# A change to a kernel

A Trainium2 kernel in Tile. Each change is traced through the code before it is run; then its result is given, and at the end why.

## The inputs

From the reference program:

~~~python
D_MODEL = 1024
BATCH = 1
SEQ = 256
DEPTH = 1
GRID_W = 64
CTX_LEN = 256
RET_HEADS = 8
RET_QK_DIM = 128
RET_V_DIM = 256
RET_QK = RET_HEADS * RET_QK_DIM
RET_V = RET_HEADS * RET_V_DIM
RET_CHUNK = 128
ROPE_BASE = 10000.0
CONV_DIM = D_MODEL
CONV_WIDTH = 31
N_BRANCHES = 2
N_GROUPS = 4
EXPERTS_PER_GROUP = 8
N_EXPERTS = N_GROUPS * EXPERTS_PER_GROUP
EXPERT_TOP_K = 2
EXPERT_FF = 512
LN_EPS = 1e-5
ALPHA = (2.0 * DEPTH) ** 0.25
BETA = (8.0 * DEPTH) ** -0.25
Q_OFF = 0
K_OFF = Q_OFF + RET_QK
V_OFF = K_OFF + RET_QK
G_OFF = V_OFF + RET_V
GLU_OFF = G_OFF + RET_V
GATE_OFF = GLU_OFF + 2 * CONV_DIM
IN_COLS = GATE_OFF + N_BRANCHES * D_MODEL
kernel_name = 'hybrid_retention_conformer_hmoe_block'
~~~

The reference program's inputs, by name, type and shape:

~~~text
x: float32 [1, 256, 1024]
c: float32 [1, 1024]
ctx: float32 [1, 256, 1024]
c_ctx: float32 [1024]
w_ada: float32 [1, 1024, 6144]
b_ada: float32 [1, 6144]
w_in: float32 [1, 1024, 10240]
b_in: float32 [1, 10240]
ret_decay_fwd: float32 [1, 8]
ret_decay_bwd: float32 [1, 8]
w_ret_out: float32 [1, 2048, 1024]
conv_dw: float32 [1, 31, 1024]
conv_dw_b: float32 [1, 1024]
conv_ln_g: float32 [1, 1024]
conv_ln_b: float32 [1, 1024]
w_conv_out: float32 [1, 1024, 1024]
b_conv_out: float32 [1, 1024]
w_mix_out: float32 [1, 1024, 1024]
b_mix_out: float32 [1, 1024]
ln1_g: float32 [1, 1024]
ln1_b: float32 [1, 1024]
w_router_grp: float32 [1, 1024, 4]
b_router_grp: float32 [1, 4]
w_router_exp: float32 [1, 1024, 32]
b_router_exp: float32 [1, 32]
w_exp_gate: float32 [1, 32, 1024, 512]
w_exp_up: float32 [1, 32, 1024, 512]
w_exp_down: float32 [1, 32, 512, 1024]
ln2_g: float32 [1, 1024]
ln2_b: float32 [1, 1024]
~~~

## The kernel

This version passes the check below. Parts that the changes do not touch are left out, as marked.

~~~python
import numpy as np
from contextlib import ExitStack
import concourse.bass as bass
import concourse.tile as tile
from concourse import mybir
from concourse._compat import with_exitstack
F32 = mybir.dt.float32
BF16 = mybir.dt.bfloat16
F32R = mybir.dt.float32r
I32 = mybir.dt.int32
AF = mybir.ActivationFunctionType
ALU = mybir.AluOpType
AX = mybir.AxisListType
PSUM = bass.MemoryType.PSUM
D = 1024
NT = 256
P = 128
K_OFF, V_OFF, G_OFF, GLU_OFF, GATE_OFF = 1024, 2048, 4096, 6144, 8192
TAPS = 31
PAD = 15
NE = 32
CAP = 64
# ... lines 23 to 38 left out
BUFS = {"W8": 4, "Q8": 3, "X8": 4, "Y8": 6, "U8": 4, "T1": 5, "b2": 2}
@with_exitstack
def tile_block(ctx, tc, a, out):
    nc = tc.nc
    V, S, G, T = nc.vector, nc.scalar, nc.gpsimd, nc.tensor
    sb = ctx.enter_context(tc.tile_pool(name="sb", bufs=1))
# ... lines 45 to 50 left out
    def big(tag, shape, name, dt=F32):
        return sb.tile(shape, dt, tag=tag, name=name, bufs=BUFS[tag])
    def row1(name, shape=(P, NT)):
        return sb.tile(list(shape), F32, tag="T1", name=name, bufs=BUFS["T1"])
    def small(shape, name, dt=F32):
        return sb.tile([P] + list(shape), dt, name=name)
# ... lines 57 to 60 left out
    def load(dst, src):
        nc.sync.dma_start(dst, src)
# ... lines 63 to 65 left out
        nc.sync.dma_start(dst, bass.AP(tensor=src.tensor, offset=src.offset, ap=[[0, P], [1, n]]))
    def bc(ap, shape):
        return ap.to_broadcast([P] + list(shape))
# ... lines 69 to 72 left out
    def load_rows(w, r0, c0, name, tag="W8"):
# ... lines 74 to 77 left out
        T.matmul(ps, st[0], mv[0], start=start, stop=False)
        T.matmul(ps, st[0], mv[1], start=False, stop=False)
        T.matmul(ps, st[1], mv[0], start=False, stop=stop)
    def keep_clock(n):
        ps = misc(f"clk{len(clk)}")
        clk.append(ps)
        for _ in range(n):
            T.matmul(ps[:, 0:P], ident, onef, start=True, stop=True)
    clk = []
    def proj_t(ps, wq, act, nk=8):
# ... lines 88 to 90 left out
    def rstd_ops(dst, var, ve, t, scale=1.0):
# ... lines 92 to 94 left out
        for _ in range(3):
# ... lines 96 to 111 left out
        V.tensor_scalar(ve, var, EPS, None, op0=ALU.add)
# ... lines 113 to 117 left out
        V.scalar_tensor_tensor(dst, t, 1.5, dst, op0=ALU.add, op1=ALU.mult)
# ... lines 119 to 121 left out
    class Slice:
        def __init__(self, src, name):
            self.src, self.name, self.q = src, name, None
        def emit(self):
            if self.q is not None:
                return
            src = self.src()
# ... lines 129 to 133 left out
    def lazy(fn, *args):
        box = []
        def get():
            if not box:
                box.append(fn(*args))
            return box[0]
# ... lines 140 to 143 left out
        for _ in range(min(n, len(conv_ops))):
# ... lines 145 to 171 left out
    ident = sb.tile([P, P], F32, name="ident")
    G.iota(ident, pattern=[[1, P]], base=0, channel_multiplier=-1, allow_small_or_imprecise_dtypes=True)
    tri = sb.tile([P, P], BF16, name="tri")
    V.tensor_scalar(tri, ident, 0.0, None, op0=ALU.is_gt)
    V.tensor_scalar(ident, ident, 0.0, None, op0=ALU.is_equal)
    V.scalar_tensor_tensor(tri, ident, float(BIG), tri, op0=ALU.mult, op1=ALU.add)
# ... lines 178 to 180 left out
    V.tensor_scalar(oner, ident, 0.0, 1.0, op0=ALU.mult, op1=ALU.add)
    onef = oner.bitcast(F32)
    zero = sb.tile([1, P], F32R, name="zero")
    V.tensor_scalar(zero, onef[0:1], 0.0, None, op0=ALU.mult)
    slot = sb.tile([P, CAP], F32, name="slot")
    G.iota(slot, pattern=[[1, CAP]], base=BIG, channel_multiplier=0, allow_small_or_imprecise_dtypes=True)
    before = sb.tile([P, 8, 8], F32, name="before")
    G.iota(before, pattern=[[-1, 8], [1, 8]], base=0, channel_multiplier=0, allow_small_or_imprecise_dtypes=True)
    V.tensor_scalar(before, before, 0.0, None, op0=ALU.is_gt)
    enum = sb.tile([P, NE], F32, name="enum")
    G.iota(enum, pattern=[[1, NE]], base=0, channel_multiplier=0, allow_small_or_imprecise_dtypes=True)
    zp = sb.tile([P, 8, NT + 2 * PAD], F32, tag="zp", name="zp", bufs=1)
# ... lines 193 to 198 left out
    for i, nm in enumerate(("ret_decay_fwd", "ret_decay_bwd")):
# ... lines 200 to 202 left out
        S.activation(l1, l1, AF.Exp, scale=-1.0)
        V.tensor_scalar(l2, l1, 1.0, None, op0=ALU.add)
# ... lines 205 to 210 left out
        V.scalar_tensor_tensor(lg, lgx, 0.0, l1, op0=ALU.min, op1=ALU.subtract)
# ... lines 212 to 220 left out
        ps = misc("pps")
# ... lines 222 to 228 left out
        for i, nm in enumerate(("conv_dw_b", "conv_ln_g", "conv_ln_b", "b_conv_out")):
# ... lines 230 to 266 left out
        ps, w = adas[cb], adas["w", cb, r]
# ... lines 268 to 273 left out
    def ada_mod(cb):
        row = adas["r", cb]
        pt = misc(f"adt{cb}", (P, 4, P))
# ... lines 277 to 288 left out
        ps = misc("pps2")
# ... lines 290 to 296 left out
        ps = misc("pbs")
        T.transpose(ps[:, 0:80], brow, ident[:80, :80])
        V.tensor_copy(bcol, ps[:, 0:80])
        ps = misc("pts", (P, 8, 32))
# ... lines 301 to 322 left out
    def conv_pair(c0):
# ... lines 324 to 328 left out
        def tap_(j, ct):
            dst = ac[ct] if j else zp[:, ct, 0:NT]
# ... lines 331 to 339 left out
    def load_glu(hb, r):
        t = big("W8", [P, 4, 512], f"wz{hb}_{r}")
        for h in range(2):
            c0 = GLU_OFF + D * h + 256 * hb
# ... lines 344 to 347 left out
    def glu(hb):
        ws = gws[hb] = [lazy(load_glu, hb, r) for r in range(2)]
        box = {}
        def mm(kq, q, between=None):
# ... lines 352 to 355 left out
            for i in range(2):
                for h in range(2):
                    if between and (i, h) in between:
                        between[(i, h)]()
                    cs = slice(256 * h + P * i, 256 * h + P * i + P)
# ... lines 361 to 389 left out
        for _ in range(n):
# ... lines 391 to 437 left out
    rope = sb.tile([P, 2, NT], F32, tag="rope", name="rope", bufs=1)
# ... lines 439 to 447 left out
    def rope_out(dst, ps, bcl, name):
        t = row1(name)
        S.activation(dst, ps, AF.Identity, bias=bcol[:, bcl:bcl + 1])
        S.activation(t[0:64], ps[64:128], AF.Identity, bias=bcol[64:128, bcl:bcl + 1])
        S.activation(t[64:128], ps[0:64], AF.Identity, bias=bcol[0:64, bcl:bcl + 1])
        V.tensor_mul(dst, dst, rope[:, 0])
        V.tensor_mul(t, t, rope[:, 1])
        V.tensor_add(dst, dst, t)
    def proj_k(h):
# ... lines 457 to 460 left out
        def mm(q):
            if hh == 0:
                qks[p] = big("X8", [P, 2, 3, NT], f"qk{p}")
# ... lines 464 to 466 left out
        def post():
            rope_out(qks[p][:, hh, 0], box["ps"][:, 0], 8 + h, f"rk{h}")
            S.activation(qks[p][:, hh, 1], box["ps"][:, 1], AF.Identity, bias=bcol[:, 8 + h:9 + h])
# ... lines 470 to 485 left out
    def proj_n(c0, acts, emit, name, ntap):
        ws = [lazy(load_rows, w_in, 512 * r, c0, f"{name}w{r}") for r in range(2)]
        box = {}
        def mm(kq, wq):
            if kq == 0:
                i = 2 * (len(nbias) % 2)
                nbias.append(name)
                box["b"] = slab[:, i:i + 2].rearrange("p i n -> p (i n)")
                bcast(box["b"], a["b_in"][0, c0:c0 + 512], 512)
                box["ps"] = [acc(f"{name}p{i}") for i in range(len(acts))]
            for i, (act, t0) in enumerate(acts):
                for kk in range(2):
                    k = 2 * kq + kk
                    mm3(box["ps"][i], (act[0][:, k, t0:t0 + P], act[1][:, k, t0:t0 + P]),
                        (wq[0][:, kk, :], wq[1][:, kk, :]), k == 0, k == 7)
# ... lines 501 to 503 left out
        for kq in range(4):
            step(lambda q, kq=kq: mm(kq, q), post if kq == 3 else None,
                 Slice(lambda kq=kq: ws[kq // 2]()[:, 2 * (kq % 2):2 * (kq % 2) + 2, :], f"{name}q{kq}"), ntap)
            yield
    def proj_v(p):
        def emit(i, ps, b):
            if i == 0:
                vs[p] = big("X8", [P, 4, 512], f"v{p}")
            V.tensor_add(vs[p][:, i], ps, b)
        return proj_n(V_OFF + 512 * p, [(ulat, 0), (ulat, P), (uctx, 0), (uctx, P)], emit, f"v{p}", NTAP[3])
    def proj_g(p):
        def emit(i, ps, b):
            if i == 0:
                srs[p] = big("Y8", [P, 2, 2, 512], f"sr{p}")
            V.tensor_add(srs[p][:, 0, i], ps, b)
            S.activation(srs[p][:, 0, i], srs[p][:, 0, i], AF.Silu)
        return proj_n(G_OFF + 512 * p, [(ulat, 0), (ulat, P)], emit, f"g{p}", NTAP[4])
    def decay_a(p):
        for h in (2 * p, 2 * p + 1):
            dp = dps[h] = big("Y8", [P, 2, 4, NT], f"dp{h}")
            S.activation(dp[:, 0, 0:2], dist[:, 0], AF.Exp, scale=lg[:, h:h + 1])
            S.activation(dp[:, 1, 0:2], dist[:, 1], AF.Exp, scale=lg[:, 8 + h:9 + h])
    def decay_b(p):
        for h in (2 * p, 2 * p + 1):
            dp = dps[h]
            S.activation(dp[:, 0, 2:4], dist[:, 2], AF.Exp, scale=lg[:, h:h + 1])
            S.activation(dp[:, 1, 2:4], dist[:, 3], AF.Exp, scale=lg[:, 8 + h:9 + h])
        for h in (2 * p, 2 * p + 1):
# ... lines 532 to 534 left out
            for t in range(2):
                G.tensor_add(dp[:, 0, t, t * P:(t + 1) * P], dp[:, 0, t, t * P:(t + 1) * P], ident)
    def decay(pos_, p):
        return call(pos_, step, lambda _: decay_a(p)) + call(pos_ + 1, step, lambda _: decay_b(p))
    def scores(h):
# ... lines 540 to 547 left out
        def post():
            dp = dps[h]
            for s in range(2):
                V.scalar_tensor_tensor(dp[:, 1, 2 * s:2 * s + 2], box[s], KSCALE, dp[:, 0, 2 * s:2 * s + 2],
                                       op0=ALU.mult, op1=ALU.mult)
        step(mm, post)
    def retain(p):
# ... lines 555 to 564 left out
        def post():
            st = sb.tile([P, 4, 6], F32, tag="st", name=f"st{p}", bufs=2)
            mv = sb.tile([P, 4, 2], F32, tag="mv", name=f"mv{p}", bufs=2)
            rs = sb.tile([P, 4], F32, tag="rs", name=f"rs{p}", bufs=2)
# ... lines 569 to 573 left out
            def fill(i):
                if more:
                    more.pop(0)()
                elif i >= 2 and i % 3 != 1:
# ... lines 578 to 583 left out
            while more:
                fill(0)
            box["n"] = mv, rs
        def post2():
            sr, (mv, rs) = srs[p], box["n"]
            for i in range(4):
                hh, t = divmod(i, 2)
                o = sr[:, 1, t, hh * NT:(hh + 1) * NT]
                V.tensor_scalar(o, box[hh][:, t], mv[:, i, 0:1], rs[:, i:i + 1], op0=ALU.subtract, op1=ALU.mult)
# ... lines 593 to 600 left out
    last = []
    def ret_t(p, c2):
        box = {}
        def mm(_):
            if c2 == 0:
                rTs[p] = big("Y8", [P, 2, 4, NT], f"rT{p}", F32R)
            ps = box["ps"] = misc(f"rt{p}_{c2}", (P, 2, NT))
            for cc in range(2):
                for t in range(2):
                    T.transpose(ps[:, cc, t * P:(t + 1) * P],
                                srs[p][:, 1, t, (2 * c2 + cc) * P:(2 * c2 + cc + 1) * P], ident)
        def post():
            rT, ps = rTs[p], box["ps"]
            S.activation(rT[:, 0, 2 * c2:2 * c2 + 2], ps, AF.Copy)
            V.tensor_sub(rT[:, 1, 2 * c2:2 * c2 + 2], ps, rT[:, 0, 2 * c2:2 * c2 + 2].bitcast(F32))
        step(mm, post)
    def ret_out(p):
        ws = [lazy(load_rows, a["w_ret_out"][0], 512 * p, 512 * ch, f"wro{p}_{ch}") for ch in range(2)]
        for i in range(4):
            ch, c2 = divmod(i, 2)
# ... lines 621 to 629 left out
                    V.tensor_copy(yaT[:, 2 * i:2 * i + 2], box["ps"])
                else:
                    V.tensor_add(yaT[:, 2 * i:2 * i + 2], yaT[:, 2 * i:2 * i + 2], box["ps"])
            step(mm, post, Slice(lambda ch=ch, c2=c2: ws[ch]()[:, :, 256 * c2:256 * c2 + 256], f"qro{p}_{i}"), NTAP[5])
            yield
    arow = dr.tile([8, 512], F32, name="arow")
    def ada_rest(cb):
        box = {}
        def b2(name, dt=F32, n=P):
            return sb.tile([n, 512], dt, tag="b2", name=f"{name}{cb}", bufs=2)
        def mul_r(r):
            w = box["w"] = load_rows(w_ada, 512 * r, 512 * cb, f"wa{cb}_{r}", "X8")
            if r == 0:
                box["ac"], box["bb"] = b2("aac"), b2("bad", n=1)
                gload(box["bb"], a["b_ada"][:, 512 * cb:512 * cb + 512])
            G.tensor_mul(w, w, bc(pcol[:, 4 * r:4 * r + 4, None], (4, 512)))
# ... lines 646 to 652 left out
        def split():
            ac = box["w"][:, 0]
            box["q"] = hi, lo = b2("ahi", F32R), b2("alo", F32R)
            S.activation(hi, ac, AF.Copy)
            G.tensor_sub(lo, ac, hi.bitcast(F32))
        def total():
# ... lines 659 to 661 left out
            S.activation(box["w"][0:1, 1], ps[0:1], AF.Copy)
# ... lines 663 to 665 left out
    def side_plan():
        rest = [ada_rest(cb) for cb in range(4, 12)]
        ops = [None] * SIDE0 + [None] * (8 * SIDE)
        for i, r in enumerate(rest):
            for j, fn in enumerate(r):
                if fn is not None:
                    n = SIDE0 + SIDE * i + j
                    while len(ops) <= n:
                        ops.append(None)
# ... lines 675 to 677 left out
    def arow_bcast(dst, sec):
        bcast(dst, arow[sec - 4:sec - 2].rearrange("r c -> (r c)"), D)
    nbox = {}
    def conv_mean(_):
        while conv_ops:
            conv_ops.pop(0)()
        mu = misc("cmu")[:, 0:NT]
        T.matmul(mu, onef, csum, start=True, stop=True)
        V.scalar_tensor_tensor(zc, mu[:, None, :].to_broadcast([P, 8, NT]), -1.0 / D, zc,
                               op0=ALU.mult, op1=ALU.add)
    def conv_sq(_):
        sq = nbox["sq"] = big("Y8", [P, 8, NT], "sq")
        S.activation(sq, zc, AF.Square)
# ... lines 691 to 695 left out
    def conv_rstd():
        crs, ve, t = row1("crs"), row1("crsv"), row1("crst")
        nbox["rs"] = crs
        def newton():
            for _ in range(3):
                G.tensor_mul(t, crs, crs)
                G.tensor_mul(t, t, ve)
                G.tensor_scalar(t, t, -0.5, 1.5, op0=ALU.mult, op1=ALU.add)
                G.tensor_mul(crs, crs, t)
        return rstd_ops(crs, nbox["var"], ve, t, 1.0 / D)[0:2] + [newton]
    def conv_norm(E, k0):
        return lambda _: E.tensor_mul(zc[:, k0:k0 + 4], zc[:, k0:k0 + 4],
                                      nbox["rs"][:, None, :].to_broadcast([P, 4, NT]))
    def conv_act(ct):
        def go(_):
            if ct == 0:
                nbox["z"] = (big("U8", [P, 8, NT], "zh", F32R), big("U8", [P, 8, NT], "zl", F32R))
            zT = nbox["z"]
            z = row1(f"zs{ct}")
            S.activation(z, zc[:, ct], AF.Silu, scale=pcol[:, 40 + ct:41 + ct], bias=pcol[:, 48 + ct:49 + ct])
            S.activation(zT[0][:, ct], z, AF.Copy)
# ... lines 717 to 720 left out
    def gate(i, ct):
        hb = ct // 2
        if (i, hb) not in gw_:
            gw_[i, hb] = lazy(load_cols, w_in, GATE_OFF + D * i + 256 * hb, f"wg{i}_{hb}")
        cs = slice((ct % 2) * P, (ct % 2) * P + P)
# ... lines 726 to 729 left out
        def post():
            if ct % 4 == 0 and i == 0:
                if ct:
                    y_split(ct - 1)
                sg_[ct // 4] = big("X8", [P, 2, 4, NT], f"sg{ct}")
            S.activation(sg_[ct // 4][:, i, ct % 4], box["ps"][:, 0:NT], AF.Sigmoid,
                         bias=bcol[:, 64 + 8 * i + ct:65 + 8 * i + ct])
        step(mm, post, Slice(lambda: gw_[i, hb]()[:, :, cs], f"qg{i}_{ct}"))
    def conv_out(ct):
# ... lines 739 to 741 left out
        cs = slice((ct % 2) * P, (ct % 2) * P + P)
# ... lines 743 to 746 left out
        def post():
            if ct == 0:
                ybox["y"] = (big("X8", [P, 8, NT], "yh", F32R), big("X8", [P, 8, NT], "yl", F32R))
            sa, y = sg_[ct // 4][:, 0, ct % 4], sg_[ct // 4][:, 1, ct % 4]
            V.scalar_tensor_tensor(y, box["ps"][:, 0:NT], pcol[:, 56 + ct:57 + ct], y, op0=ALU.add, op1=ALU.mult)
# ... lines 752 to 754 left out
        step(mm, post, Slice(lambda: gw_["c", hb]()[:, :, cs], f"qco{ct}"))
    def y_split(ct):
        y = sg_[ct // 4][:, 1, ct % 4]
        S.activation(ybox["y"][0][:, ct], y, AF.Copy)
# ... lines 759 to 764 left out
    def cols(dst, src):
        load(dst.rearrange("p (r k) -> p r k", r=2), src.rearrange("(r p k) -> p r k", r=2, k=4))
    def arow_flat(sec):
        return arow[sec - 4:sec - 2].rearrange("r c -> (r c)")
    def rows_load(_):
        arow_bcast(tmp[:, 1], 4)
        bcast(tmp[:, 0], a["b_mix_out"][0], D)
        arow_bcast(gtf, 10)
    def rows_load2(_):
        for q in range(2):
            ln1[q] = row1(f"ln1_{q}")
            G.memset(ln1[q], 0.0)
            for i, nm in enumerate(("ln1_g", "ln1_b")):
                gload(ln1[q][64 * i:64 * i + 33:32], a[nm].rearrange("o (c q f) -> q (o c) f", c=2, q=2)[q])
# ... lines 779 to 783 left out
    def rows_use(_):
        for t in range(2):
            V.scalar_tensor_tensor(xr[:, t], xr[:, t], ALPHA, tmp[:, 0], op0=ALU.mult, op1=ALU.add)
        G.tensor_scalar(cf[:, 0], cf[:, 0], 1.0, 1.0, op0=ALU.mult, op1=ALU.add)
# ... lines 788 to 792 left out
    gtf = sb.tile([P, D], F32, name="gtf")
    xr = big("Y8", [P, 2, D], "xr")
    tmp = big("Y8", [P, 2, D], "tmp")
    ln1 = {}
    def weave(main, *sides):
        at = {}
        for side in sides:
            for pos_, fn in side:
                at.setdefault(pos_, []).append(fn)
        n = 0
        for g in main:
            for _ in g:
                n += 1
                for fn in at.pop(n, []):
# ... lines 807 to 823 left out
    body = ["X8"] + ["W8"] * 3 + ["Q8", "W8"] + ["Q8"] * 2 + ["X8"] * 2
    first = ["S8", "X8"] + ["Y8"] * 4 + ["zp", "U8"] + body + ["Y8"]
    cyc = ["S8", "X8"] + ["Y8"] * 3 + body[1:] + ["Y8"]
    slots = first + ["S8", "X8"] + ["Y8"] * 4 + ["U8"] + body[1:] + ["Y8"]
    while len(slots) < NCYC:
        slots += ["S8", "X8"] + ["Y8"] * 4 + body[1:] + ["Y8"]
    while len(slots) < 6 * NE - 24:
        slots += cyc
    while len(slots) < 6 * NE:
        slots += ["S8", "X8"] + body + ["Y8"]
    wts = {}
    plan = []
    for e0 in range(0, NE, 2):
        for e in (e0, e0 + 1):
            for nm in ("gate", "up"):
                plan += [(e, nm, r) for r in range(2)]
        if e0 == 0:
            plan = [(0, "gate", 1), (0, "up", 1), (1, "gate", 1), (1, "up", 1),
# ... lines 842 to 863 stand in the diff
    step(distances2)
    weave([one(proj_k, 1), one(proj_q, 0), one(proj_q, 1), proj_v(0), proj_g(0)], decay(4, 0))
    for p in range(3):
        h = 2 * p
        weave([one(proj_k, h + 2), one(proj_k, h + 3), one(proj_q, h + 2), one(proj_q, h + 3),
               proj_v(p + 1), proj_g(p + 1), ret_out(p)],
              call(1, scores, h), call(2, scores, h + 1), call(4, retain_all, p),
# ... lines 871 to 874 left out
    weave([one(gate, 0, 0), one(gate, 0, 1), one(gate, 1, 0), one(gate, 1, 1),
           one(gate, 0, 2), one(gate, 0, 3), one(gate, 1, 2), one(gate, 1, 3), ret_out(3)],
          call(1, scores, 6), call(2, scores, 7), call(4, lambda: last.append(retain(3))), call(QPOS, step, lambda _: last[0]()),
# ... lines 878 to 891 left out
    for ct in range(4, 8):
        conv_out(ct)
        if ct == NL[9]:
            step(lambda _: load(xr, a["x"][0].rearrange("(t p) d -> p t d", p=P)))
# ... lines 896 to 899 left out
    def mix_q(cb, kq, box):
        def mm(q):
# ... lines 902 to 908 left out
            for n, t in order:
                for kk in range(2):
                    k = 2 * n + kk
                    mm3(box["ps"][t], (yT[0][:, k, t * P:(t + 1) * P], yT[1][:, k, t * P:(t + 1) * P]),
                        (box[n][0][:, kk, :], box[n][1][:, kk, :]), k == 0, k == 7)
        def post():
            if kq == 3:
                cs = slice(512 * cb, 512 * cb + 512)
                r_ = [sb.tile([P, 512], F32, tag="b2", name=f"r{cb}_{t}", bufs=2) for t in range(2)]
                for t in range(2):
                    V.tensor_mul(r_[t], box["ps"][t], tmp[:, 1, cs])
                    V.tensor_add(xr[:, t, cs], xr[:, t, cs], r_[t])
                    V.bn_stats(st1[:, t, cb], xr[:, t, cs])
# ... lines 922 to 925 left out
    wr = sb.tile([P, 8, 36], F32, tag="wr", name="wr", bufs=1)
    rb = small((36,), "rb")
    def router_load(_):
        wrg = row1("wrg", (P, 2, 16))
        gload(wrg, a["w_router_grp"][0].rearrange("(r p k) e -> p r (k e)", p=P, r=2))
        wre = row1("wre", (P, 2, 128))
# ... lines 932 to 934 left out
        for o, n, nm in ((0, 4, "b_router_grp"), (4, 32, "b_router_exp")):
            gload(rb[:, o:o + n], bass.AP(tensor=a[nm].tensor, offset=a[nm].offset, ap=[[0, P], [1, n]]))
    def router_fold(_):
        wf = tmp[:, 0, 0:288].rearrange("p (k e) -> p k e", k=8)
        G.tensor_mul(wf, wr, bc(fsh[:, :, None], (8, 36)))
        G.tensor_mul(wr, wr, bc(fsc[:, :, None], (8, 36)))
        V.tensor_reduce(wsum[:, 0], wf.rearrange("p k e -> p e k"), op=ALU.add, axis=AX.X)
        V.tensor_reduce(wsum[:, 1], wr.rearrange("p k e -> p e k"), op=ALU.add, axis=AX.X)
    def router_fold2(_):
        ps = misc("rbias")[:, 0:72].rearrange("p (i e) -> p i e", i=2)
        T.matmul(ps, onef, wsum, start=True, stop=True)
# ... lines 946 to 948 left out
    xrk = xr.rearrange("p t (r q k) -> p t r k q", r=2, k=4)
    rtr = {}
    def router_t(r, t):
        if "x" not in rtr:
            rtr["x"] = big("U8", [P, 8, NT], "xnT")
            rtr["pl"] = [acc(f"plog{i}") for i in range(2)]
        ps = misc(f"ut{r}{t}", (P, 4, P))
        for k in range(4):
            T.transpose(ps[:, k], xrk[:, t, r, k], ident)
        S.activation(rtr["x"][:, 4 * r:4 * r + 4, t * P:(t + 1) * P], ps, AF.Copy)
# ... lines 959 to 966 left out
    for cb in range(2):
# ... lines 968 to 982 left out
                step(lambda _: load_root("root1"))
    side_plan()
    run_steps()
    assert not side_ops and not conv_ops
    load_to(NL[8])
    lns = [sb.tile([P, 512], F32R, tag="b2", name=f"lns{q}", bufs=2) for q in range(2)]
    for q in range(2):
# ... lines 990 to 996 stand in the diff
    router_mm(0, 0)
    router_mm(0, 1)
    keep_clock(KC0)
    router_t(1, 1)
    router_mm(1, 0)
    keep_clock(KC1)
    router_mm(1, 1)
# ... lines 1004 to 1006 left out
    V.tensor_scalar(ng1, mv1[:, :, 0], -1.0, None, op0=ALU.mult)
    rstd_pair(rs1, mv1[:, :, 1], "l1")
    V.tensor_mul(nb1, ng1, rs1)
    for t in range(2):
        V.scalar_tensor_tensor(L[:, t], wsum[:, 1], ng1[:, t:t + 1], rtr["pl"][t][:, 0:36],
                               op0=ALU.mult, op1=ALU.add)
        V.scalar_tensor_tensor(L[:, t], L[:, t], rs1[:, t:t + 1], rb, op0=ALU.mult, op1=ALU.add)
# ... lines 1014 to 1021 stand in the diff
        cmp, rk = row1(name + "c", (P, 2, 2, n, n)), small((2, n), name)
        gt, eq = cmp[:, 0], cmp[:, 1]
        vi, vj = bc(val[:, :, :, None], (2, n, n)), bc(val[:, :, None, :], (2, n, n))
        V.tensor_tensor(eq, vi, vj, op=ALU.is_equal)
        V.tensor_tensor(gt, vi, vj, op=ALU.is_gt)
        V.tensor_mul(eq, eq, bc(before[:, None, 0:n, 0:n], (2, n, n)))
        V.tensor_add(gt, gt, eq)
        V.tensor_reduce(rk, gt.rearrange("p t i j -> p t j i"), op=ALU.add, axis=AX.X)
        return rk
    og, m8 = small((2, 4), "og"), small((2, 8), "m8")
    ig4, ig = row1("ig4", (P, 2, 4, 8)), small((2, 8), "ig")
    M, W = sb.tile([P, 2, 32], BF16, name="M"), small((2, 32), "W")
    def spread(dst, v8):
        V.tensor_mul(dst.rearrange("p t (g j) -> p t g j", g=4), bc(v8[:, :, None, :], (2, 4, 8)),
                     bc(og[:, :, :, None], (2, 4, 8)))
    V.tensor_scalar(og, rank(lgr, 4, "rkg"), 1.0, None, op0=ALU.is_lt)
    V.tensor_mul(ig4, ler, bc(og[:, :, :, None], (2, 4, 8)))
# ... lines 1039 to 1046 stand in the diff
        return qx.tile(list(shape), F32, tag=tag, name=name, bufs=2)
    def keep_clock2(n, tag="mi"):
        if n:
            pclk = bank(tag, f"clkq{len(clk)}")
            clk.append(pclk)
            for _ in range(n):
                T.matmul(pclk[:, 0:P], ident, onef, start=True, stop=True)
    lnb = {}
    for cb in range(2):
# ... lines 1056 to 1067 left out
    def weights():
# ... lines 1069 to 1071 left out
        V.tensor_reduce(gm, lgr, op=ALU.max, axis=AX.X)
        V.tensor_sub(ge, lgr, bc(gm, (2, 4)))
        S.activation(ge, ge, AF.Exp)
        V.tensor_reduce(em, ig, op=ALU.max, axis=AX.X)
        V.tensor_sub(ig, ig, bc(em, (2, 8)))
        S.activation(ig, ig, AF.Exp)
        V.tensor_reduce(gs, ge, op=ALU.add, axis=AX.X)
        V.reciprocal(gs, gs)
        V.tensor_reduce(es, ig, op=ALU.add, axis=AX.X)
        V.reciprocal(es, es)
        V.tensor_mul(ig, ig, bc(es, (2, 8)))
        V.tensor_mul(ig, ig, m8)
        V.tensor_reduce(sw, ig, op=ALU.add, axis=AX.X)
        V.reciprocal(sw, sw)
        V.tensor_mul(sw, sw, gs)
        V.tensor_mul(ig, ig, bc(sw, (2, 8)))
        spread(W, ig)
# ... lines 1089 to 1096 stand in the diff
        ohr = ohrs[c] = sb.tile([P, 2, 4, CAP], F32R, tag="rope", name=f"ohr{c}", bufs=1)
        for t in range(2):
            V.tensor_tensor(ohr[:, t], bc((pos if c else ppos)[:, t, 4 * c:4 * c + 4, None], (4, CAP)),
                            bc(slot[:, None, :], (4, CAP)), op=ALU.is_equal)
        xe[c] = big("X8" if c == 1 else "U8", [P, 8, 4 * CAP], f"xe{c}")
        if c == 0:
            V.tensor_copy(pos, ppos)
        yield
        for k2 in (2, 3, 0, 1):
            ps = bank("mi", f"ga{c}_{k2}", (P, 2, 4 * CAP))
# ... lines 1107 to 1113 stand in the diff
                    V.tensor_scalar(xe[c][:, k], ps[:, kk], fsc[:, k:k + 1], fsh[:, k:k + 1],
                                    op0=ALU.mult, op1=ALU.add)
                else:
                    S.activation(xe[c][:, k], ps[:, kk], AF.Identity, scale=fsc[:, k:k + 1], bias=fsh[:, k:k + 1])
# ... lines 1118 to 1124 stand in the diff
        for hf in range(2):
            T.matmul(ps[64 * hf:64 * hf + 64, j], xe[c][:, k, CAP * i:CAP * i + CAP],
                     w[:, k % 4, NT * hf:NT * hf + NT], start=start, stop=stop)
    def swiglu(e, ps):
        h = row1(f"h{e}")
        S.activation(h, ps[:, 0], AF.Silu)
        V.tensor_mul(h, h, ps[:, 1])
        return h
    def hidden(e):
        ps = bank("gu", f"gu{e}", (P, 2, NT))
        for j in range(2):
            for k in range(8):
                gate_up(ps, e, j, k, k == 0, k == 7)
        return swiglu(e, ps)
# ... lines 1139 to 1145 stand in the diff
                    for k in range(4 * r, 4 * r + 4):
                        gate_up(ps[e], e, j, k, False, j == 1 and k == 3)
            if r:
                rest()
# ... lines 1150 to 1160 stand in the diff
        if e0 == 0:
# ... lines 1162 to 1176 stand in the diff
        hT.append(hidden_t(e0 + 1, hs[1]))
        next(side, None)
        ds_ = {}
# ... lines 1180 to 1206 stand in the diff
        ps = [bank("dn", f"dn{e0}_1_{q}")[:, 0:256] for q in range(2)]
        ds_[1] = sb.tile([P, 512], F32, tag="b2", name=f"ds{e0}_1", bufs=2)
        def stats(t, q):
            V.bn_stats(st2[:, t, q], yacc[:, t, 256 * q:256 * q + 256])
        def down_half(q):
# ... lines 1212 to 1218 stand in the diff
        scatter(0)
        product(ps[1], 1, half[1])
        for q in range(2):
            for t in range(2):
                stats(t, q)
        down_scale(1)
        py = {}
# ... lines 1226 to 1232 stand in the diff
            for t in range(2):
                stats(t, 2 + q)
    def overflow():
        room = row1("room", (P, 5, NE))
        wov, we, eq = room[:, 0:2], room[:, 2:4], room[:, 4]
        V.tensor_scalar(wov, pos, float(BIG + CAP - 1), None, op0=ALU.is_gt)
        V.tensor_mul(wov, wov, W)
        e_f = small((1,), "e_f")
        V.memset(e_f, 0.0)
        wc = small((2, 1), "wc")
        hid = big("U8", [P, 2, 4, NT], "ohid")
        ow = big("Y8", [P, 4, 512], "ow")
        hn = hid[:, 0].rearrange("p (t j) n -> p t (j n)", t=2)
        hTo = hid[:, 1]
        xoT = big("Y8", [P, 8, NT], "xoT")
        for k in range(8):
# ... lines 1249 to 1255 stand in the diff
                    V.tensor_add(xoT[:, k], xoT[:, k], pt)
            V.tensor_scalar(xoT[:, k], xoT[:, k], fsc[:, k:k + 1], fsh[:, k:k + 1], op0=ALU.mult, op1=ALU.add)
        with tc.For_i(0, NE, 1) as e:
            V.tensor_scalar(eq, enum, e_f, None, op0=ALU.is_equal)
            V.tensor_mul(we, wov, bc(eq[:, None, :], (2, NE)))
            V.tensor_reduce(wc, we, op=ALU.add, axis=AX.X)
            V.tensor_scalar(e_f, e_f, 1.0, None, op0=ALU.add)
            pg = {}
            for nm, tag in (("gate", "gu"), ("up", "dn")):
                w = a[f"w_exp_{nm}"][0][bass.ds(e, 1)].rearrange("o (r p k) f -> p r (o k) f", p=P, r=2)
                for t in range(2):
                    pg[nm, t] = bank(tag, f"o{nm}{t}")
                for r in range(2):
                    load(ow, w[:, r])
                    for t in range(2):
                        for k in range(4):
                            T.matmul(pg[nm, t], xoT[:, 4 * r + k, t * P:(t + 1) * P], ow[:, k],
                                     start=(r == 0 and k == 0), stop=(r == 1 and k == 3))
            for t in range(2):
                S.activation(hn[:, t], pg["gate", t], AF.Silu)
                V.tensor_mul(hn[:, t], hn[:, t], pg["up", t])
            for j in range(2):
                pt = bank("mi", f"oht{j}", (P, 2, NT))
                for jj in range(2):
                    for t in range(2):
                        cc = 2 * j + jj
                        T.transpose(pt[:, jj, t * P:(t + 1) * P], hn[:, t, cc * P:(cc + 1) * P], ident)
                V.tensor_copy(hTo[:, 2 * j:2 * j + 2], pt)
            wd = a["w_exp_down"][0][bass.ds(e, 1)].rearrange("o (c p) d -> p (o c) d", p=P)
            for cb in range(2):
                cs = slice(512 * cb, 512 * cb + 512)
                load(ow, wd[:, :, cs])
                for t in range(2):
                    py = bank("y", f"oy{cb}_{t}")
                    for cc in range(4):
                        T.matmul(py, hTo[:, cc, t * P:(t + 1) * P], ow[:, cc], start=(cc == 0), stop=(cc == 3))
                    r_ = sb.tile([P, 512], F32, tag="b2", name=f"oyr{cb}_{t}", bufs=2)
                    V.tensor_mul(r_, py, gtf[:, cs])
                    V.scalar_tensor_tensor(yacc[:, t, cs], r_, wc[:, t], yacc[:, t, cs],
# ... lines 1295 to 1301 stand in the diff
        for i, op in enumerate((ALU.mult, ALU.add)):
            for t in range(2):
                if i:
                    V.scalar_tensor_tensor(yacc[:, t, cs], lnb[1, cb], ALPHA, yacc[:, t, cs], op0=ALU.mult, op1=op)
                else:
                    V.scalar_tensor_tensor(yacc[:, t, cs], xr[:, t, cs], ALPHA, lnb[0, cb], op0=ALU.mult, op1=op)
    next(g0)
    next(g0)
    def rest():
        for _ in g0:
            pass
        weights()
        gather_w(0)
        pcnt = bank("dn", "pcnt")
        for t in range(2):
            T.matmul(pcnt[:, 0:NE], oneh, M[:, t], start=(t == 0), stop=(t == 1))
        V.tensor_reduce(cnt, pcnt[:, 0:NE], op=ALU.max, axis=AX.X)
        V.tensor_copy(cnt_i, cnt)
    ln2 = None
    for e0 in range(0, NE, 2):
        load_to(6 * e0 + len(first))
        side = iter(())
        if e0 % 4 == 2 and e0 + 2 < NE:
            side = gather(e0 // 4 + 1)
        expert_pair(e0, side)
        for _ in side:
            pass
        load_to(6 * e0 + 12 + len(cyc))
        if e0 % 4 == 2 and e0 + 2 < NE:
            gather_w(e0 // 4 + 1)
        if e0 == NE - 4:
            with tc.If(nc.values_load(cnt_i[0:1, 0:1], min_val=0, max_val=NT) > CAP):
                overflow()
        if e0 == LN2[0]:
            ln2 = big("Y8", [P, 2, D], "ln2")
            gload(ln2[0:1, 0], a["ln2_g"])
            gload(ln2[0:1, 1], a["ln2_b"])
        if e0 == LN2[1]:
            for i in range(4):
                ps = bank("mi", f"l2r{i}")
                cs = slice(512 * (i % 2), 512 * (i % 2) + 512)
                T.matmul(ps, onef[0:1], ln2[0:1, i // 2, cs], start=True, stop=True)
                S.activation(ln2[:, i // 2, cs], ps, AF.Copy)
# ... lines 1345 to 1349 left out
    V.scalar_tensor_tensor(nb2, mv2[:, :, 0], -1.0, rs2, op0=ALU.mult, op1=ALU.mult)
    for cb in (1, 0):
        cs = slice(512 * cb, 512 * cb + 512)
        S.activation(yacc[:, 1, cs], yacc[:, 1, cs], AF.Identity, scale=rs2[:, 1:2], bias=nb2[:, 1:2])
    for E, t, cb in ((V, 0, 0), (V, 0, 1), (G, 1, 1), (V, 1, 0)):
        cs = slice(512 * cb, 512 * cb + 512)
        o = yacc[:, t, cs]
        if t:
            E.tensor_mul(o, o, ln2[:, 0, cs])
            E.tensor_add(o, o, ln2[:, 1, cs])
        else:
            E.scalar_tensor_tensor(o, o, mv2[:, 0, 0:1], ln2[:, 0, cs], op0=ALU.subtract, op1=ALU.mult)
            E.scalar_tensor_tensor(o, o, rs2[:, 0:1], ln2[:, 1, cs], op0=ALU.mult, op1=ALU.add)
        nc.sync.dma_start(out[0, P * t:P * t + P, cs], o)
def constants():
# ... lines 1365 to 1367 left out
    ang = np.concatenate([(t // 64).astype(np.float32)[:, None] * inv,
                          (t % 64).astype(np.float32)[:, None] * inv], axis=-1)
    cos, sin = np.cos(ang.astype(np.float64)).T, np.sin(ang.astype(np.float64)).T
    tab = np.stack([np.concatenate([cos, cos]), np.concatenate([-sin, sin])], axis=1)
    return {"rope_tab": np.ascontiguousarray(tab.astype(np.float32))}
_INS = ["x", "c", "ctx", "c_ctx", "w_ada", "b_ada", "w_in", "b_in", "ret_decay_fwd", "ret_decay_bwd",
        "w_ret_out", "conv_dw", "conv_dw_b", "conv_ln_g", "conv_ln_b", "w_conv_out", "b_conv_out",
        "w_mix_out", "b_mix_out", "ln1_g", "ln1_b", "w_router_grp", "b_router_grp", "w_router_exp",
        "b_router_exp", "w_exp_gate", "w_exp_up", "w_exp_down", "ln2_g", "ln2_b"]
_OUTS = [((1, NT, D), "float32")]
# ... lines 1378 to 1394 left out
~~~

## The check

Each version is built for the chip and then run in the instruction-level simulator with its race detector on. The run must end, and the outputs must be finite and agree with the reference within bounds. A version can fail by a data race, a semaphore race, a deadlock, NaN or inf, wrong values, a read of memory that it has not written, or a refusal by the build. The simulator fills memory that was never written with NaN and refuses most reads of bytes that still belong to an earlier tile. Tile gives a tile its slot at its first write; tiles of one tag take their slots in the order in which the code first writes them, while other ready work may be reordered; a deadlock over slots is found when the kernel is built.

## Change 1, to the kernel above

~~~diff
--- before.py
+++ after.py
@@ -842,22 +842,27 @@
                     (0, "gate", 0), (0, "up", 0), (1, "gate", 0), (1, "up", 0)]
         plan += [(e, "down", cb) for cb in range(2) for e in (e0, e0 + 1)]
     ends = []
+    def load_cols_of(which, c0, n):
+        for t, src, d0 in which:
+            for h in range(2):
+                load(t[:, 2 * h:2 * h + 2, c0:c0 + n], src[h][:, :, d0 + c0:d0 + c0 + n])
     def load_to(n):
         while len(wts) < min(n, len(plan)):
             i = len(wts)
             e, nm, r = plan[i]
-            if nm == "down":
-                src = a["w_exp_down"][0, e].rearrange("(c p) d -> p c d", p=P)[:, :, 512 * r:512 * r + 512]
+            t = sb.tile([P, 4, 512], F32, tag=slots[i], name=f"w{nm}{e}_{r}", bufs=BUFS.get(slots[i], 1))
+            if nm != "down":
+                load(t, a[f"w_exp_{nm}"][0, e, 512 * r:512 * r + 512].rearrange("(p k) f -> p k f", p=P))
+            elif e < NE - 2:
+                t = t.rearrange("p (j c) f -> p j (c f)", j=2)
+                load(t, a["w_exp_down"][0, e, 256 * r:256 * r + 256].rearrange("(p j) d -> p j d", j=2))
             else:
-                src = a[f"w_exp_{nm}"][0, e, 512 * r:512 * r + 512].rearrange("(p k) f -> p k f", p=P)
-            t = sb.tile([P, 4, 512], F32, tag=slots[i], name=f"w{nm}{e}_{r}", bufs=BUFS.get(slots[i], 1))
-            ends.append((t, src))
-            if i < len(plan) - 2:
-                load(t, src)
-            elif i == len(plan) - 1:
-                for q in range(2):
-                    for t_, src_ in ends[-2:]:
-                        load(t_[:, :, 256 * q:256 * q + 256], src_[:, :, 256 * q:256 * q + 256])
+                ends.append((t, a["w_exp_down"][0, e].rearrange("(h p j) d -> h p j d", h=2, j=2), 512 * r))
+                if r == 0:
+                    load_cols_of(ends[-1:], 0, 512)
+                elif i == len(plan) - 1:
+                    load_cols_of(ends[-2:], 0, 256)
+                    load_cols_of(ends[-2:], 256, 256)
             wts[e, nm, r] = t
     step(distances)
     proj_k(0)
@@ -990,7 +995,9 @@
         cs = slice(256 * q, 256 * q + 256)
         S.activation(lns[0][:, cs], ln1[q], AF.Copy)
         G.tensor_sub(lns[1][:, cs], ln1[q], lns[0][:, cs].bitcast(F32))
-    xns = (big("U8", [P, 2, D], "xnh", F32R), big("U8", [P, 2, D], "xnl", F32R))
+    xns = [big("U8", [P, 2, D], f"xn{s}", F32R).rearrange("p t (r k q) -> p t r k q", r=2, k=4) for s in "hl"]
+    def xn_low(E, t, r):
+        E.tensor_sub(xns[1][:, t, r], xrk[:, t, r], xns[0][:, t, r].bitcast(F32))
     mv1 = small((2, 2), "mv1")
     rs1, nb1, ng1 = small((2,), "rs1"), small((2,), "nb1"), small((2,), "ng1")
     router_t(1, 0)
@@ -1014,8 +1021,8 @@
     S.activation(xr[:, 0], xr[:, 0], AF.Identity, scale=rs1[:, 0:1], bias=nb1[:, 0:1])
     G.tensor_scalar(xr[:, 1], xr[:, 1], rs1[:, 1:2], nb1[:, 1:2], op0=ALU.mult, op1=ALU.add)
     for t in range(2):
-        S.activation(xns[0][:, t], xr[:, t], AF.Copy)
-    G.tensor_sub(xns[1][:, 0], xr[:, 0], xns[0][:, 0].bitcast(F32))
+        S.activation(xns[0][:, t], xrk[:, t], AF.Copy)
+    xn_low(G, 0, slice(0, 2))
     lgr = L[:, :, 0:4]
     ler = L[:, :, 4:36].rearrange("p t (g j) -> p t g j", g=4)
     def rank(val, n, name):
@@ -1039,8 +1046,7 @@
     V.tensor_reduce(ig, ig4.rearrange("p t g j -> p t j g"), op=ALU.add, axis=AX.X)
     V.tensor_scalar(m8, rank(ig, 8, "rke"), 2.0, None, op0=ALU.is_lt)
     spread(M, m8)
-    late = [slice(512, 1024), slice(0, 512)]
-    V.tensor_sub(xns[1][:, 1, late[0]], xr[:, 1, late[0]], xns[0][:, 1, late[0]].bitcast(F32))
+    xn_low(V, 1, 1)
     psx.close()
     qx = ctx.enter_context(tc.tile_pool(name="qx", bufs=2, space=PSUM))
     def bank(tag, name, shape=(P, 512)):
@@ -1089,8 +1095,8 @@
     cnt = small((1,), "cnt")
     cnt_i = small((1,), "cnt_i", I32)
     xe = {}
-    xnhk = [u.rearrange("p t (r q k) -> p t r k q", r=2, k=4) for u in xns]
     ohq = sb.tile([P, 4, 2, 4, CAP], F32, tag="zp", name="ohq", bufs=1)
+    dhs = [ohq[:, 2 + cb].rearrange("p t e s -> p (t e s)").bitcast(F32R) for cb in range(2)]
     ohrs = {}
     st2 = small((2, 4, 6), "st2")
     def gather(c):
@@ -1107,7 +1113,7 @@
             for kk in range(2):
                 k = 2 * k2 + kk
                 for i, (t, s) in enumerate(((0, 0), (0, 1), (1, 0), (1, 1))):
-                    T.matmul(ps[:, kk], xnhk[s][:, t, k // 4, k % 4], ohr[:, t], start=(i == 0), stop=(i == 3))
+                    T.matmul(ps[:, kk], xns[s][:, t, k // 4, k % 4], ohr[:, t], start=(i == 0), stop=(i == 3))
             for kk in range(2):
                 k = 2 * k2 + kk
                 if kk and c:
@@ -1118,7 +1124,7 @@
             yield
     def gather_w(c):
         for t in range(2):
-            V.tensor_mul(ohq[:, c % 4, t], ohrs[c][:, t].bitcast(F32), bc(W[:, t, 4 * c:4 * c + 4, None], (4, CAP)))
+            V.tensor_mul(ohq[:, c % 2, t], ohrs[c][:, t].bitcast(F32), bc(W[:, t, 4 * c:4 * c + 4, None], (4, CAP)))
     def gate_up(ps, e, j, k, start, stop):
         c, i = divmod(e, 4)
         w = wts[e, ("gate", "up")[j], k // 4]
@@ -1139,7 +1145,7 @@
     def first_hidden():
         ps = [bank("gu", f"gu{e}", (P, 2, NT)) for e in range(2)]
         for e in range(2):
-            T.matmul(ps[e], zero, xns[0][0:1, 0, 0:512], start=True, stop=False)
+            T.matmul(ps[e], zero, xns[0][0:1, 0, 0], start=True, stop=False)
         for r in (1, 0):
             for e in range(2):
                 for j in range(2):
@@ -1150,11 +1156,13 @@
         return [swiglu(e, ps[e]) for e in range(2)]
     def hidden_t(e, h):
         pt = bank("mi", f"ht{e}", (P, 2, P))
+        hj = h.rearrange("p (q j) -> p j q", j=2)
         for j in range(2):
-            T.transpose(pt[:, j], h[:, j * P:(j + 1) * P], ident)
+            T.transpose(pt[:, j], hj[:, j], ident)
         hT = row1(f"hT{e}", (P, 2, P))
         V.tensor_copy(hT, pt)
         return hT
+    behind = []
     def expert_pair(e0, side):
         c, i = divmod(e0, 4)
         next(side, None)
@@ -1162,15 +1170,19 @@
             hs = first_hidden()
         else:
             hs = [hidden(e0)]
+            while behind:
+                behind.pop(0)()
             next(side, None)
             hs.append(hidden(e0 + 1))
             next(side, None)
         hT = [hidden_t(e0, hs[0])]
         pt = bank("mi", f"st{e0}")
         for t in range(2):
-            T.transpose(pt[:, t * P:(t + 1) * P], ohq[:, c % 4, t, i:i + 2].rearrange("p e s -> p (e s)"), ident)
-        sT = row1(f"sT{e0}")
-        V.tensor_copy(sT, pt[:, 0:NT])
+            T.transpose(pt[:, t * P:(t + 1) * P], ohq[:, c % 2, t, i:i + 2].rearrange("p e s -> p (e s)"), ident)
+        sT = sb.tile([P, NT], F32R, tag="T1", name=f"sT{e0}", bufs=BUFS["T1"])
+        ws = sb.tile([P, 1], F32, tag="ws", name=f"ws{e0}", bufs=2)
+        V.tensor_scalar(sT, pt[:, 0:NT], 0.0, None, op0=ALU.is_gt)
+        V.tensor_reduce(ws, pt[:, 0:NT], op=ALU.add, axis=AX.X)
         last = e0 + 2 == NE
         if last:
             keep_clock2(KT[0], "gu")
@@ -1180,27 +1192,43 @@
         def product(ps, cb, cs):
             for ch in range(4):
                 for x in range(2):
+                    if last:
+                        w = wts[e0 + x, "down", cb][:, ch, cs]
+                    else:
+                        w = wts[e0 + x, "down", ch // 2][:, ch % 2, 512 * cb:512 * cb + 512]
                     T.matmul(ps[64 * x:64 * x + 64], hT[x][:, ch % 2, 64 * (ch // 2):64 * (ch // 2) + 64],
-                             wts[e0 + x, "down", cb][:, ch, cs], start=(ch == 0), stop=(ch == 3))
+                             w, start=(ch == 0), stop=(ch == 3))
                     if last and (cb, ch, x) == (0, 0, 0):
                         keep_clock2(KT[1], "gu")
         def down(cb):
             ps = bank("dn", f"dn{e0}_{cb}")
             product(ps, cb, slice(0, 512))
             ds_[cb] = sb.tile([P, 512], F32, tag="b2", name=f"ds{e0}_{cb}", bufs=2)
-            V.tensor_mul(ds_[cb], ps, gtf[:, 512 * cb:512 * cb + 512])
+            weigh(ds_[cb], ps, slice(512 * cb, 512 * cb + 512))
+            if not last:
+                d, dh = ds_[cb], dhs[cb]
+                S.activation(dh, d, AF.Copy)
+                V.tensor_sub(d.bitcast(F32R), d, dh.bitcast(F32))
+                ds_[cb] = dh, d.bitcast(F32R)
+        def weigh(dst, ps, cs):
+            V.scalar_tensor_tensor(dst, ps, ws, gtf[:, cs], op0=ALU.mult, op1=ALU.mult)
         def scatter(cb):
             cs = slice(512 * cb, 512 * cb + 512)
             for t in range(2):
                 py = bank("y", f"y{e0}_{cb}_{t}")
-                T.matmul(py, sT[:, t * P:(t + 1) * P], ds_[cb], start=True, stop=True)
+                st_ = sT[:, t * P:(t + 1) * P]
+                if last:
+                    T.matmul(py, st_.bitcast(F32), ds_[cb], start=True, stop=True)
+                else:
+                    for i in range(2):
+                        T.matmul(py, st_, ds_[cb][i], start=(i == 0), stop=(i == 1))
                 V.tensor_add(yacc[:, t, cs], yacc[:, t, cs], py)
         if not last:
             down(0)
             down(1)
             next(side, None)
             scatter(0)
-            scatter(1)
+            behind.append(lambda: scatter(1))
             next(side, None)
             return
         half = [slice(256 * q, 256 * q + 256) for q in range(2)]
@@ -1212,7 +1240,7 @@
             product(ps[q], 1, half[q])
             down_scale(q)
         def down_scale(q):
-            V.tensor_mul(ds_[1][:, half[q]], ps[q], gtf[:, 512 + 256 * q:768 + 256 * q])
+            weigh(ds_[1][:, half[q]], ps[q], slice(512 + 256 * q, 768 + 256 * q))
         load_root("root2")
         down(0)
         down_half(0)
@@ -1226,7 +1254,7 @@
         for q in range(2):
             for t in range(2):
                 py[t] = bank(("y", "gu")[q], f"y{e0}_1_{t}_{q}")[:, 0:256]
-                T.matmul(py[t], sT[:, t * P:(t + 1) * P], ds_[1][:, half[q]], start=True, stop=True)
+                T.matmul(py[t], sT[:, t * P:(t + 1) * P].bitcast(F32), ds_[1][:, half[q]], start=True, stop=True)
             cs = slice(512 + 256 * q, 768 + 256 * q)
             for t in range(2):
                 V.tensor_add(yacc[:, t, cs], yacc[:, t, cs], py[t])
@@ -1249,7 +1277,7 @@
             for s in range(2):
                 pt = bank("mi", f"oxt{k}_{s}", (P, 2, P))
                 for t in range(2):
-                    T.transpose(pt[:, t], xnhk[s][:, t, k // 4, k % 4].bitcast(F32), ident)
+                    T.transpose(pt[:, t], xns[s][:, t, k // 4, k % 4].bitcast(F32), ident)
                 if s == 0:
                     V.tensor_copy(xoT[:, k], pt)
                 else:
@@ -1295,7 +1323,7 @@
                                            op0=ALU.mult, op1=ALU.add)
     g0 = gather(0)
     next(g0)
-    V.tensor_sub(xns[1][:, 1, late[1]], xr[:, 1, late[1]], xns[0][:, 1, late[1]].bitcast(F32))
+    xn_low(V, 1, 0)
     yacc = xr
     for cb in range(2):
         cs = slice(512 * cb, 512 * cb + 512)
~~~

### Trace

1. Hunks in order.
- H1 `load_to`: the "down" tile of experts 0..29 becomes `[P,2,1024]` of rows `256r+2p+j`; experts 30, 31 keep `[P,4,512]`, loaded by `load_cols_of`. Tags and sizes unchanged.
- H2: `xns` become views `p t r k q` of the two U8 F32R tiles; new `xn_low`.
- H3, H4, H15: the writes of `xns` read `xrk`.
- H5: `xnhk` removed; `dhs[cb]` are F32R views of `ohq[:, 2+cb]`.
- H6, H8, H14: readers use `xns`.
- H7: `gather_w` writes `ohq[:, c % 2]`.
- H9: `hidden_t` transposes strided columns; `behind` list.
- H10: deferred calls after `hidden(e0)`; `sT` is an F32R 0/1 mask (T1); new `ws` (tag ws, bufs 2).
- H11: new weight index in `product`, `weigh`, hi/lo split, two-matmul scatter, `scatter(1)` deferred.
- H12, H13: last pair uses `weigh` and `sT.bitcast(F32)`.

2. Contraction index. `gate_up` puts FF half `hf` on partitions `64*hf..` with 256 columns, so `h[64hf+s, n]` is FF `256hf+n`. `hj[:, j]` takes columns `2q+j`, so `hT[q, j, 64hf+s]` is FF `256hf+2q+j`. `product` at `ch` uses j=`ch%2`, hf=`ch//2`. The weight `wts[e,"down",ch//2][:, ch%2]` holds row `256*(ch//2)+2p+ch%2`; ch=3, p=5 gives FF 267 on both sides. For the last pair `t[:, 2h+j]` gets row `256h+2p+j`, index ch=2h+j, columns from `d0=512r`. Both forms match.

3. Last loads. The plan ends (30,0), (31,0), (30,1), (31,1). The first two load all 512 columns at `r == 0`. Entry (30,1) only appends; at the last index `ends[-2:]` is (30,1), (31,1), loaded in columns 0:256 and 256:512 for h=0,1. Every byte is written once. `down(0)` now needs both r tiles, but both were already loaded ahead of the pair, so no slot wait is added.

4. `xns` layout. Old: column `r*512+q*4+k` read through `xnhk`. New: the tile stores `(r k q)` and is written from `xrk`, so `xns[s][:, t, r, k, q]` is the same element. High parts: both t by ScalarE. Low parts: t=0 both r on GpSimd, (1,1) and (1,0) on VectorE; `late[0]` was columns 512:1024, which is r=1. The gather order k2=2,3 needs r=1 first; `xn_low(V,1,0)` stands after the first `next(g0)`, before any matmul is traced. The copies have three free dims, the count `ig4` already uses on VectorE; SBUF operands only on GpSimd. The zero matmul reads `[1,4,128]`, 512 elements, the r=0 high part written in H3. `xn_low(V,1,0)` reads `xr` before `yacc` overwrites it, in trace order.

5. `ohq` halves. Chunk c is read by pairs 4c and 4c+2; `gather_w(c+1)` runs after pair 4c+2 and writes slot (c+1)%2, last read by chunk c-1. c=0: slot 0; c=1: slot 1; c=7: slot 1, written after pair 26. Slots 2, 3 are 512 elements each and belong only to `dhs`; each is written by `S.activation(dh, d, AF.Copy)` before `tensor_sub` and the matmul read it. No overlap remains.

6. Weights. `pt[:, 0:NT]` has partition (e,s), column token, value W. Does a slot row hold more than one token? The lines that build `pos` are left out; a one-hot on `pos == slot` gives one token per slot, so the row sum `ws` is that weight, and `is_gt 0` is the mask. Empty rows give ws=0 and mask 0. `weigh` has one PSUM tensor input, with a `[P,1]` SBUF scalar. `d = ps*ws*gtf`, `dh` rounded, `d - dh` the remainder; mask times (hi+lo) equals the old product. A mask of 0/1 is exact in F32R.

7. Deferred `scatter(1)`. It closes over `sT`, `ds_`, `e0` of its own call; its inner `i` is local. Pair 0 defers into pair 2, pair 28 into pair 30; the last pair returns nothing to `behind`, so the list empties. `ds` for cb=1 (b2, bufs 2) and `dhs[1]` are read before the next `down` is traced. `yacc` adds commute, and pair 30's stats come after the pop.

8. T1 slots, bufs 5. Per pair: h0, h1, hT0, hT1, sT. The old sT now lives until after `hidden(e0)`: h0 and old sT make two, then it is released before h1, hT0, sT, hT1. The peak stays at five or below, without a cycle.

9. Across the `tc.If` at e0=28. Pair 28's `scatter(1)` is traced in pair 30, after the block that holds `overflow()`. Live across the block: `sT28` (T1), `ds28_1` (b2), `ws` released. Inside: `room` takes one T1 slot, four are free. `oyr{cb}_{t}` takes b2 four times in turn, each released after its `scalar_tensor_tensor`; one of two slots is free, since `ds28_0` is released after `scatter(0)`. `oyr0_0` takes that slot; `oyr0_1` can take it again after release if slots come from a free pool, which the stated rule (slot at first write) allows. Under strict rotation it would wait on `ds28_1`, whose reader follows the block, a cycle at build. Other b2 holders such as `lns` have readers in left-out lines. One free slot suffices by the printed code.

10. F32R legality. `ohq` is declared F32; VectorE writes slots 0, 1 as F32, and `dhs` is written through an F32R view by ScalarE, so the bytes the F32R matmul reads come from an F32R output. `d` is different: `weigh` writes it as F32, then `V.tensor_sub(d.bitcast(F32R), d, dh.bitcast(F32))` rewrites it whole in place as F32R. The last writer before the matmul rounds to F32R. The in-place form is exact overlap on a two-input op. Whether the builder tests the last writer or every writer of a tensor read as F32R, the Trainium skill does not say; all other F32R operands here are tiles declared F32R. The scatter matmul has 128×128 stationary, 512 columns, output from partition 0, one bank, `start` on i=0 only. The strided fp32 transpose input steps 2 elements along the partition, a legal later-dim step.

11. PSUM bank. `V.tensor_scalar` and `V.tensor_reduce` both read `pt` on VectorE, after the transposes; no second engine reads `pt`. `ws` adds one small padded SBUF tag; the total cannot be formed.

12. Weighing. Index maps, coverage and slot counts all close. Two possible refusals remain: the F32R view over F32-declared `ds` and `ohq`, and the b2 slot held across the `If`. Neither is certain. The riskiest access is the matmul read of `d.bitcast(F32R)`, closed by the `tensor_sub` that writes it whole as F32R. The forecast is a pass, with a build refusal next.

Verdict before the run: it passes the check (chance of passing: 62 in 100).

### Result

The version deadlocked.

~~~text
DeadlockException: Deadlock detected!
Tile oyr0_0_7882 (needed by I-7722, BassTileConditionalBlock from kernel.py::1361) is waiting for a slot of tag 'b2' of pool 'sb' (bufs=2); only 1 of that tag's slots is held (by ds28_1_7678), but this control-flow block can't start until as many are free as its body uses.
If the tiles on a line above must be live at the same time, raise bufs= for their tag or give some of them another tag.
  line 1419, in kernel: with tile.TileContext(nc) as tc:
~~~

## Trying a fix

Step 9 reached the tiles of this fault, but took one free slot to suffice. The deferred `scatter(1)` of pair 28 keeps `ds28_1` in one of the 2 `b2` slots, while the block needs both free for `oyr0_0` and its successors. The repair must drain `behind` before `tc.If`; other pairs keep their deferral.

~~~diff
--- before.py
+++ after.py
@@ -1359,4 +1359,6 @@
             gather_w(e0 // 4 + 1)
         if e0 == NE - 4:
+            while behind:
+                behind.pop(0)()
             with tc.If(nc.values_load(cnt_i[0:1, 0:1], min_val=0, max_val=NT) > CAP):
                 overflow()
~~~

With `scatter(1)` of pair 28 traced before the block, both `b2` slots can be released, and `sT28` also leaves T1. Pair 30 then finds `behind` empty, and each addition to `yacc` still happens once. No tile or byte is added. The remaining risk is a fault hidden by the build stop: the F32R views over F32 tiles, or the precision of the split. Neither looks likely, so a pass is expected. Chance of passing: 83 in 100.

The patched version was refused by the build.

~~~text
DOES NOT COMPILE: [INTERNAL_ERROR] [NCC_INLA001] Unhandled exception with message: === BIR verification failed ===
Reason: Instruction output is consumed by FP32r matmult I-5148 but is not rounded to FP32r
Instruction: I-5059
Opcode: TensorTensor
Instruction Source: (TensorTensor: I-5059)Source Kernel "kernel:"File "kernel.py",line 1127
Output index: 0
Argument AP:
Access Pattern: [[2048,128],[1,256]]
Offset: 0
Memory Location: {ohq_4940}@SB<0,19200>(128x8192)#Internal DebugInfo: <ohq_4940||[128, 4, 2, 4, 64]>
[cut]
~~~

### A second try, on top of the first

The first fault is gone: the build passed the slot stage, and a fault that the deadlock hid shows. The message is cut after its memory location. I-5059 at line 1127 is the `tensor_mul` of `gather_w`: its output is F32, offset 0, 256 elements, in `ohq_4940`. FP32r matmul I-5148 must read `dhs`, which starts at element 1024, so the bytes are disjoint; the refusal goes by memory location. Change 1 set it off with `.bitcast(F32R)` over the F32 `ohq`. `ds` has the same slip, since `weigh` writes F32 before `tensor_sub`. One repair is to let every writer of both tiles round. `ohq` then holds the weight as rounded high and remainder, which frees no extra space; `weigh` leaves its product in PSUM.

~~~diff
--- before.py
+++ after.py
@@ -1096,6 +1096,6 @@
     cnt_i = small((1,), "cnt_i", I32)
     xe = {}
-    ohq = sb.tile([P, 4, 2, 4, CAP], F32, tag="zp", name="ohq", bufs=1)
-    dhs = [ohq[:, 2 + cb].rearrange("p t e s -> p (t e s)").bitcast(F32R) for cb in range(2)]
+    ohq = sb.tile([P, 4, 2, 4, CAP], F32R, tag="zp", name="ohq", bufs=1)
+    dhs = [ohq[:, 2 + cb].rearrange("p t e s -> p (t e s)") for cb in range(2)]
     ohrs = {}
     st2 = small((2, 4, 6), "st2")
@@ -1125,5 +1125,8 @@
     def gather_w(c):
         for t in range(2):
-            V.tensor_mul(ohq[:, c % 2, t], ohrs[c][:, t].bitcast(F32), bc(W[:, t, 4 * c:4 * c + 4, None], (4, CAP)))
+            oh, wb = ohrs[c][:, t].bitcast(F32), bc(W[:, t, 4 * c:4 * c + 4, None], (4, CAP))
+            V.tensor_mul(ohq[:, 0, t], oh, wb)
+            V.tensor_sub(ohq[:, 1, t], wb, ohq[:, 0, t].bitcast(F32))
+            V.tensor_mul(ohq[:, 1, t], ohq[:, 1, t].bitcast(F32), oh)
     def gate_up(ps, e, j, k, start, stop):
         c, i = divmod(e, 4)
@@ -1178,10 +1181,12 @@
         hT = [hidden_t(e0, hs[0])]
         pt = bank("mi", f"st{e0}")
-        for t in range(2):
-            T.transpose(pt[:, t * P:(t + 1) * P], ohq[:, c % 2, t, i:i + 2].rearrange("p e s -> p (e s)"), ident)
+        for s in range(2):
+            for t in range(2):
+                T.transpose(pt[:, (2 * s + t) * P:(2 * s + t + 1) * P],
+                            ohq[:, s, t, i:i + 2].rearrange("p e s -> p (e s)").bitcast(F32), ident)
         sT = sb.tile([P, NT], F32R, tag="T1", name=f"sT{e0}", bufs=BUFS["T1"])
         ws = sb.tile([P, 1], F32, tag="ws", name=f"ws{e0}", bufs=2)
         V.tensor_scalar(sT, pt[:, 0:NT], 0.0, None, op0=ALU.is_gt)
-        V.tensor_reduce(ws, pt[:, 0:NT], op=ALU.add, axis=AX.X)
+        V.tensor_reduce(ws, pt, op=ALU.add, axis=AX.X)
         last = e0 + 2 == NE
         if last:
@@ -1204,11 +1209,13 @@
             ps = bank("dn", f"dn{e0}_{cb}")
             product(ps, cb, slice(0, 512))
-            ds_[cb] = sb.tile([P, 512], F32, tag="b2", name=f"ds{e0}_{cb}", bufs=2)
-            weigh(ds_[cb], ps, slice(512 * cb, 512 * cb + 512))
-            if not last:
-                d, dh = ds_[cb], dhs[cb]
-                S.activation(dh, d, AF.Copy)
-                V.tensor_sub(d.bitcast(F32R), d, dh.bitcast(F32))
-                ds_[cb] = dh, d.bitcast(F32R)
+            d = sb.tile([P, 512], F32 if last else F32R, tag="b2", name=f"ds{e0}_{cb}", bufs=2)
+            weigh(d if last else ps, ps, slice(512 * cb, 512 * cb + 512))
+            if last:
+                ds_[cb] = d
+            else:
+                dh = dhs[cb]
+                S.activation(dh, ps, AF.Copy)
+                V.tensor_sub(d, ps, dh.bitcast(F32))
+                ds_[cb] = dh, d
         def weigh(dst, ps, cs):
             V.scalar_tensor_tensor(dst, ps, ws, gtf[:, cs], op0=ALU.mult, op1=ALU.mult)
~~~

Every printed writer of `ohq` and of the split `ds` now outputs F32R, so the rounding rule is met. High and remainder restore the weight in `ws` to nearly fp32. The weights of one chunk are overwritten only after pair 4c+2 has transposed them, an order Tile keeps. The four transposes fill one 512-column bank, and no tile grows. In-place PSUM weighing keeps one PSUM tensor input. Risks are a type check on these operands and a hidden numeric fault. Chance of passing: 79 in 100.

The patched version passed the check.

The run confirms both repairs together for the check; the patched version was not run on a chip. The patch cures the deadlock and satisfies the rounding rule. It gives up pair 28's deferral and the two-chunk buffering of `ohq`; the hi/lo scatter and the other deferrals stay. The drain could also stand at the end of pair 28, behind `behind.append(lambda: scatter(1))`. The first try says that the repair must drain `behind`, which is too strict: the message also offers a larger `bufs=` or another tag, and neither was tried. No run tested the `ds` hunk alone, so its need is not proven.

## Why change 1 failed

The rule for slots comes from the message: a control-flow block cannot start until as many slots of a tag are free as its body uses. Before the change `scatter(1)` ran inside its own pair, so the readers of both `ds` tiles of pair 28 were traced before the `If`, and the block found both slots free.

The second fault is a refusal by the build's verifier, which the deadlock had hidden. Its rule also comes from a message: an instruction whose output an FP32r matmul consumes must round that output to FP32r. The refused output did not overlap `dhs`, so for `ohq` the rule was applied to the whole tile and not to the bytes read. The kernel before the change met it, because `ohq` was read only by fp32 transposes and the scatter matmul had fp32 operands. A view through `.bitcast(F32R)` changes the type for one access; it does not change what the tile's other writers put out.

On a chip. The build stops while the instructions are being ordered, so no program exists and nothing reaches a chip.

The trace in hindsight. Step 9 reached the right place and the right tiles, then closed with "One free slot suffices by the printed code." It assumed that tiles inside a `tc.If` take slots one at a time from the free pool, as in straight-line code, and it tied the deadlock only to "strict rotation". The rule of a slot at first write does not say how many slots a block needs free at its entry. Step 12 then stated that "slot counts all close", which was false for tag "b2", and called this risk a "build refusal"; a cycle over slots found at build is a deadlock.

Step 10 asked the right question, whether the builder tests the last writer or every writer of a tensor read as F32R, and left it open. The second run answers it for `ohq`: a writer of other bytes of the tile was enough for a refusal. That the bytes of `dhs` came from an F32R output was true but did not decide the case. For `ds`, written first as F32 and then whole as F32R, no run gives an answer, since the last patch changed it together with `ohq`. Step 12 named both risks and still forecast a pass; each of them stopped a build.

To carry over. When a change defers a tile's last reader past a `tc.If`, check every tag that the block's body uses: the block needs its slots free at entry, so a tile of that tag held across the block can deadlock the build even with one slot free. When a matmul reads an F32R view of a tile, check every writer of that tile, not the writer of the viewed bytes alone.
